# Hybrid layer: gated recurrence, causal attention and SwiGLU feed-forward

A Trainium2 kernel in Tile, and a series of changes to it. Each change is traced through the code, then its result is given.

The kernel computes one layer over 256 tokens: a gated recurrence and a causal attention branch are mixed by sigmoid gates, projected, normalized, passed through a gated feed-forward block and normalized again. `stage` loads a weight tile into `wraw`, or every fourth one into `late` from the feed-forward loop on, and splits it into a high and a low part in `whi` and `wlo`, or in two slots of `big` for the loads marked `held`. `fetch` stages ahead of use, so that up to four split tiles are ready when one is popped for TensorE. For the down projection, a seven-product scheme needs sums of weight quarters; `sum_weights` builds them by DMAs from GpSimd in the DRAM tiles of `mixed_weights`, each DMA held back by a dummy add into `mark` of an element given as `behind`. Most activations live in the twelve 8 KiB slots of `big`; `klp` and `hd2` are closed by `scan.close()` before `late` and `gate` open. Waits between engines and DMAs follow from the tracked reads and writes of each tile.

## The inputs

The reference program's inputs, by name, type and shape:

~~~text
x: float32 [1, 256, 1024]
w_in: float32 [1, 1024, 9216]
lb_logits: float32 [2, 1024]
hgrn_norm_w: float32 [1, 1024]
w_branch_a: float32 [1, 1024, 1024]
w_branch_b: float32 [1, 1024, 1024]
b_gate: float32 [1, 2048]
w_out: float32 [1, 1024, 1024]
ln1_w: float32 [1, 1024]
ln1_b: float32 [1, 1024]
w_ffn_in: float32 [1, 1024, 5632]
w_ffn_down: float32 [1, 2816, 1024]
ln2_w: float32 [1, 1024]
ln2_b: float32 [1, 1024]
~~~

## The kernel

This version passes the check below.

~~~python
import math
from contextlib import ExitStack
import numpy as np
import concourse.bass as bass
import concourse.tile as tile
from concourse import mybir
from concourse._compat import with_exitstack
F32 = mybir.dt.float32
F32R = mybir.dt.float32r
U32 = mybir.dt.uint32
AF = mybir.ActivationFunctionType
ALU = mybir.AluOpType
PSUM = bass.MemoryType.PSUM
P = 128
T = 256
NT = T // P
D = 1024
KC = D // P
H = 8
FF = 2816
NF = FF // P
LEVELS = 7
ALPHA = 2.0 ** 0.25
LN_EPS = 1e-5
RMS_EPS = 1e-6
SCALE = P ** -0.5
NEG = -1e30
LOOKAHEAD = 3
WARM = 7
EARLY = 4
HOLD_IN = 2
KQ = 8
KW = 16
PRODUCTS = (11, "u1", "u2", "u3", 22, "u4", 21)
SUMS = (("u1", 11), ("u3", 12), ("u1", 12, "add"), ("u3", 22, "add"),
        ("u2", "u1"), ("u2", 22, "add"), ("u4", "u2"), ("u4", 21, "add"))
C_COS = 0
C_SIN = C_COS + T
C_CAUSAL = C_SIN + T
C_MASK = C_CAUSAL + 3 * P
C_END = C_MASK + LEVELS * P
ORDER = np.concatenate([np.arange(P), np.arange(T - 1, P - 1, -1)])
def shape_constants():
    c = np.zeros((P, C_END), np.float32)
    i = np.arange(P)
    c[:, C_CAUSAL:C_CAUSAL + P] = np.where(i[None, :] <= i[:, None], 0.0, NEG)
    c[:, C_CAUSAL + 2 * P:C_MASK] = np.where(i[None, :] >= i[:, None], 0.0, NEG)
    half = P // 2
    inv = np.float32(10000.0) ** (-np.arange(half, dtype=np.float32) / np.float32(half))
    ang = np.arange(T, dtype=np.float32)[:, None] * inv.astype(np.float32)[None, :]
    cos = np.cos(ang.astype(np.float64)).astype(np.float32)[ORDER].T
    sin = np.sin(ang.astype(np.float64)).astype(np.float32)[ORDER].T
    c[:, C_COS:C_COS + T] = np.concatenate([cos, cos], 0)
    c[:, C_SIN:C_SIN + T] = np.concatenate([-sin, sin], 0)
    for l in range(LEVELS):
        n = 2 ** l
        b, r = i >> (l + 1), (i >> l) & 1
        m = (b[:, None, None, None] == np.arange(64 // n)[None, :, None, None]) & \
            (r[:, None, None, None] == np.arange(2)[None, None, :, None]) & np.ones((1, 1, 1, n), bool)
        c[:, C_MASK + l * P:C_MASK + (l + 1) * P] = m.reshape(P, P)
    return np.concatenate([np.eye(P, dtype=np.float32), c], 1)
def plan():
    blocks, steps = [], []
    def block(*key):
        if key not in blocks:
            blocks.append(key)
        return blocks.index(key)
    def add(w, k0, kn, c0, n, held=False):
        steps.append((block(w, k0, kn, c0 if isinstance(c0, tuple) else (c0,), n), kn, held))
    def quarter(k0, b):
        i, j = divmod(b, 10)
        return block("w_ffn_down", k0 + (i - 1) * KQ // 2, KQ // 2, ((j - 1) * 512,), 512)
    def feat(w, c0, n):
        for c in range(c0, c0 + n, 256):
            add(w, 0, 8, c, 256)
    def tok(w, c0, n):
        for c in range(c0, c0 + n, 512):
            add(w, 0, 4, c, 512)
            add(w, 4, 4, c, 512)
    tok("w_in", 1024, 512)
    feat("w_in", 1536, 512)
    feat("w_in", 0, 1024)
    tok("w_in", 2048, 1024)
    feat("w_in", 3072, 1024)
    feat("w_in", 8192, 1024)
    feat("w_in", 7168, 1024)
    for c in range(2):
        feat("w_in", 5120 + c * 512, 512)
        feat("w_in", 4096 + c * 512, 512)
        tok("w_in", 6144 + c * 512, 512)
    feat("w_branch_a", 0, 1024)
    feat("w_branch_b", 0, 1024)
    for k in range(0, KC, 2):
        add("w_out", k, 2, 0, 1024)
    for j in range(0, EARLY, 2):
        for k in range(0, KC, 4):
            add("w_ffn_in", k, 4, (j * P, FF + j * P), 256, j < HOLD_IN)
    for j in range(EARLY, NF, 2):
        add("w_ffn_in", 0, 8, j * P, 256)
        add("w_ffn_in", 0, 8, FF + j * P, 256)
    for b in PRODUCTS:
        for k in range(0, KW, KQ):
            steps.append(((k, b) if isinstance(b, str) else quarter(k, b), KQ // 2, False))
    for k in range(KW, NF, 2):
        add("w_ffn_down", k, 2, 0, 1024)
    sums = [((k, op[0]), (k, op[1]) if isinstance(op[1], str) else quarter(k, op[1]), len(op) == 3)
            for op in SUMS for k in range(0, KW, KQ)]
    return blocks, steps, sums
@with_exitstack
def hybrid_layer_kernel(ctx: ExitStack, tc, x, xT, vecs, wts, ln1_w, ln1_b, ln2_w, ln2_b, consts, out):
    nc = tc.nc
    pool = lambda name, bufs, **kw: ctx.enter_context(tc.tile_pool(name=name, bufs=bufs, **kw))
    cp = pool("cp", 1)
    wraw = pool("wraw", 3)
    whi = pool("whi", 4)
    wlo = pool("wlo", 4)
    big = pool("big", 12)
    sm = pool("sm", 2)
    scan = ExitStack()
    klp = scan.enter_context(tc.tile_pool(name="klp", bufs=1))
    hd2 = scan.enter_context(tc.tile_pool(name="hd2", bufs=2))
    mm = pool("mm", 4, space=PSUM)
    aux = pool("aux", 4, space=PSUM)
    def slot(name, dt=F32):
        return big.tile([P, 2048], dt, tag="s8", name=name)
    def r32(ap):
        return ap.bitcast(F32)
    class Pair:
        def __init__(self, name):
            self.parts = [slot(f"{name}{i}", F32R).rearrange("p (k u t) -> p k u t", k=KC // 2, u=2)
                          for i in range(2)]
        def __getitem__(self, key):
            u, ks, ts = key
            if isinstance(ks, int):
                i, ks = divmod(ks, KC // 2)
            else:
                i, k0 = divmod(ks.start, KC // 2)
                ks = slice(k0, k0 + ks.stop - ks.start)
            return self.parts[i][:, ks, u, ts]
        def both(self, k):
            i, k = divmod(k, KC // 2)
            return self.parts[i][:, k, :, :]
    _, loads, sums = plan()
    mixed_weights = {}
    def source(at):
        if not isinstance(at, tuple):
            return wts[at]
        if at not in mixed_weights:
            mixed_weights[at] = tc.dram_tile([P, 2048], F32, name=f"{at[1]}_{at[0]}")
        return mixed_weights[at]
    ready = []
    state = {"next": 0}
    def split(dst_h, dst_l, src):
        nc.scalar.copy(dst_h, src)
        nc.vector.tensor_sub(dst_l, src, r32(dst_h))
    def ks_of(pieces):
        at = np.cumsum((0,) + tuple(pieces))
        return [slice(int(a), int(b)) for a, b in zip(at[:-1], at[1:])]
    def stage(pieces=None, eng=nc.vector):
        i = state["next"]
        if i >= len(loads):
            return
        state["next"] += 1
        at, k, held = loads[i]
        src = source(at).rearrange("p (k c) -> p k c", k=k)
        view = lambda z: z.rearrange("p (k c) -> p k c", k=k)
        home, tag = (late, "late") if state.get("four") and i % 4 == 0 else (wraw, "raw")
        raw = view(home.tile([P, 2048], F32, tag=tag, name=f"raw{i}"))
        if held:
            h, l = view(slot(f"wh{i}", F32R)), view(slot(f"wl{i}", F32R))
        else:
            h = view(whi.tile([P, 2048], F32R, tag="h", name=f"wh{i}"))
            l = view(wlo.tile([P, 2048], F32R, tag="l", name=f"wl{i}"))
        for ks in ks_of(pieces or (k,)):
            nc.sync.dma_start(raw[:, ks, :], src[:, ks, :])
            nc.scalar.copy(h[:, ks, :], raw[:, ks, :])
            yield
            eng.tensor_sub(l[:, ks, :], raw[:, ks, :], r32(h[:, ks, :]))
            yield
        ready.append((h, l))
    mark = cp.tile([P, 1], F32, tag="mark", name="mark")
    def sum_weights(behind):
        dst, src, add = sums.pop(0)
        tc.keep_in_program_order(nc.gpsimd.tensor_tensor(mark, behind, behind, op=ALU.add))
        more = dict(accum_op=ALU.add, max_dma_last_dim=2048) if add else {}
        tc.keep_in_program_order(nc.gpsimd.dma_start(source(dst), source(src), **more))
    def fetch(ahead=LOOKAHEAD):
        while state["next"] < len(loads) and len(ready) < 1 + ahead:
            list(stage())
        return ready.pop(0)
    def prefetch(n):
        for _ in range(n):
            list(stage())
    xTr = slot("xTr").rearrange("p (k t) -> p k t", k=KC)
    xTh = slot("xTh", F32R).rearrange("p (k t) -> p k t", k=KC)
    xTl = slot("xTl", F32R).rearrange("p (k t) -> p k t", k=KC)
    vec = cp.tile([P, 5 * H], F32, tag="vec", name="vec")
    ident = cp.tile([P, P], F32, tag="ident", name="ident")
    cst = klp.tile([P, C_END], F32, tag="cst", name="cst")
    causal = cst[:, C_CAUSAL:C_MASK]
    cos = cst[:, C_COS:C_COS + T]
    sin = cst[:, C_SIN:C_SIN + T]
    masks = cst[:, C_MASK:C_END].bitcast(U32).rearrange("p (l t) -> p l t", l=LEVELS)
    ones = klp.tile([P, P], F32R, tag="ones", name="ones")
    half = cp.tile([P, 4], F32, tag="half", name="half")
    nw = vec[:, 16:24]
    bg = vec[:, 24:40]
    lb = cp.tile([P, 2 * H], F32, tag="lb", name="lb")
    def lower_bounds():
        lbm = cp.tile([P, 4 * H], F32, tag="lbm", name="lbm")
        nc.vector.tensor_max(lbm[:, 0:H], vec[:, 0:H], vec[:, H:2 * H])
        nc.vector.tensor_sub(lbm[:, H:2 * H], vec[:, 0:H], lbm[:, 0:H])
        nc.vector.tensor_sub(lbm[:, 2 * H:3 * H], vec[:, H:2 * H], lbm[:, 0:H])
        lbe = cp.tile([P, 4 * H], F32, tag="lbe", name="lbe")
        nc.scalar.activation(lbe[:, 0:2 * H], lbm[:, H:3 * H], AF.Exp)
        nc.vector.tensor_add(lbe[:, 2 * H:3 * H], lbe[:, 0:H], lbe[:, H:2 * H])
        nc.vector.reciprocal(lbe[:, 3 * H:4 * H], lbe[:, 2 * H:3 * H])
        nc.vector.tensor_mul(lb[:, 0:H], lbe[:, 0:H], lbe[:, 3 * H:4 * H])
        nc.vector.tensor_scalar(lb[:, H:2 * H], lb[:, 0:H], -1.0, 1.0, op0=ALU.mult, op1=ALU.add)
    def feat_pair(name, ah=None, al=None):
        ah, al = (xTh, xTl) if ah is None else (ah, al)
        wh, wl = fetch()
        ps = mm.tile([P, 2, T], F32, tag="mm", name=name)
        for f in range(2):
            feat_steps(ps[:, f, :], wh, wl, f, ah, al, range(KC))
        return ps
    def feat_steps(ps, wh, wl, f, ah, al, ks, k0=0):
        wcol = slice(f * P, (f + 1) * P)
        for k in ks:
            kk = k0 + k
            nc.tensor.matmul(ps, wh[:, k, wcol], ah[:, kk, :], start=(kk == 0), stop=False)
            nc.tensor.matmul(ps, wh[:, k, wcol], al[:, kk, :], start=False, stop=False)
            nc.tensor.matmul(ps, wl[:, k, wcol], ah[:, kk, :], start=False, stop=(kk == KC - 1))
    def feat_first(pss, tiles):
        for q, (wh, wl) in enumerate(tiles):
            for k in range(4):
                for f, ps in enumerate(pss):
                    feat_steps(ps, wh, wl, f, xTh, xTl, (k,), 4 * q)
    def tok_chunk(name, evac):
        pss = [mm.tile([P, 512], F32, tag="mm", name=f"{name}_{t}") for t in range(NT)]
        for q in range(2):
            wh, wl = fetch()
            for t in range(NT):
                ts = slice(t * P, (t + 1) * P)
                for k in range(4):
                    kk = 4 * q + k
                    nc.tensor.matmul(pss[t], xTh[:, kk, ts], wh[:, k, :], start=(kk == 0), stop=False)
                    nc.tensor.matmul(pss[t], xTl[:, kk, ts], wh[:, k, :], start=False, stop=False)
                    nc.tensor.matmul(pss[t], xTh[:, kk, ts], wl[:, k, :], start=False, stop=(kk == KC - 1))
            yield
        for t in range(NT):
            evac(t, pss[t])
    halves = lambda z: z.rearrange("p (u h t) -> p u h t", u=NT, h=H)
    Fg, Kt, Qg = halves(slot("Fg")), halves(slot("Kt")), halves(slot("Qg"))
    by_half = lambda ps: ps.rearrange("p (u t) -> p u t", u=NT)
    def forget(h, ps):
        nc.scalar.activation(Kt[:, :, h, :], by_half(ps), AF.Sigmoid, scale=-1.0)
        nc.scalar.activation(Fg[:, :, h, :], by_half(ps), AF.Sigmoid)
        nc.vector.tensor_scalar(Fg[:, :, h, :], Fg[:, :, h, :], lb[:, H + h:H + h + 1], lb[:, h:h + 1],
                                op0=ALU.mult, op1=ALU.add)
    ET = mybir.EngineType
    with tc.manual_schedule(engines={ET.PE, ET.DVE, ET.Activation}):
        act = cp.tile([P, 2], F32, tag="act", name="act")
        nc.vector.memset(act, 0.0)
        nc.scalar.activation(act[:, 0:1], act[:, 1:2], AF.Exp)
        one = klp.tile([P, P], F32, tag="one", name="one")
        nc.vector.memset(one, 1.0)
        nc.scalar.copy(ones, one)
        warm = aux.tile([P, P], F32, tag="aux", name="warm")
        for _ in range(WARM):
            nc.tensor.matmul(warm, one, one, start=True, stop=True)
        nc.vector.memset(half, -0.5)
        for q in range(2):
            w = stage((1, 1, 1, 1))
            for k in range(4 * q, 4 * q + 4):
                nc.sync.dma_start(xTr[:, k, :], xT[:, k, :])
                split(xTh[:, k, :], xTl[:, k, :], xTr[:, k, :])
                next(w)
                next(w)
            list(w)
        nc.sync.dma_start(vec, vecs)
        hf0 = [aux.tile([P, T], F32, tag="aux", name=f"hf0{f}") for f in range(4)]
        feat_first(hf0, [ready.pop(0) for _ in range(2)])
        list(stage((4, 4)))
        lower_bounds()
        list(stage())
        for f in range(4):
            forget(f, hf0[f])
    for j in range(2, 4):
        ps = feat_pair(f"hf{j}")
        if j == 2:
            tc.keep_in_program_order(nc.sync.dma_start(ident, consts[:, :P]))
            tc.keep_in_program_order(nc.sync.dma_start(cst, consts[:, P:]))
        for f in range(2):
            forget(2 * j + f, ps[:, f, :])
    for j in range(4):
        ps = feat_pair(f"hq{j}")
        sg = hd2.tile([P, 2, T], F32, tag="sg", name=f"sgq{j}")
        nc.scalar.activation(sg, ps, AF.Sigmoid)
        for f in range(2):
            h = 2 * j + f
            nc.vector.scalar_tensor_tensor(Qg[:, :, h, :], by_half(ps[:, f, :]), lb[:, H + h:H + h + 1],
                                           by_half(sg[:, f, :]), op0=ALU.mult, op1=ALU.mult)
    hv = slot("hv").rearrange("p (t d) -> p t d", t=NT)
    hgs = slot("hgs").rearrange("p (h t) -> p h t", h=H)
    yah = slot("yah", F32R).rearrange("p (h t) -> p h t", h=H)
    yal = slot("yal", F32R).rearrange("p (h t) -> p h t", h=H)
    def free_view(ap, offset, dims):
        return bass.AP(ap.tensor, ap.offset + offset, [ap.ap[0]] + dims)
    def earlier(z, n, h0=0, nh=H):
        return free_view(z, h0 * P, [[P, nh], [2 * n, 64 // n], [H * P + n, NT], [1, n]])
    def later(z, n, h0=0, nh=H):
        return free_view(z, h0 * P + n, [[P, nh], [2 * n, 64 // n], [H * P - n, NT], [1, n]])
    def hgrn_steps():
        Qt, SD = halves(slot("Qt")), halves(slot("SD"))
        Tt = slot("Tt")
        nc.vector.tensor_mul(Qt, Qg, Fg)
        kq, kqh, kql = slot("kq"), slot("kqh", F32R), slot("kql", F32R)
        flat = lambda z: z.rearrange("p u h t -> p (u h t)")
        nc.vector.tensor_mul(kq, flat(Kt), flat(Qg))
        nc.scalar.copy(kqh, kq)
        nc.vector.tensor_sub(kql, kq, r32(kqh))
        for g in range(4):
            ps = aux.tile([P, 4, P], F32, tag="aux", name=f"sd{g}")
            cs = slice(g * 512, (g + 1) * 512)
            row = ps.rearrange("p h t -> p (h t)")
            nc.tensor.matmul(row, ones, kqh[:, cs], start=True, stop=False)
            nc.tensor.matmul(row, ones, kql[:, cs], start=False, stop=True)
            nc.vector.tensor_tensor(SD[:, g // 2, 4 * (g % 2):4 * (g % 2) + 4, :], ps,
                                    ident[:, None, :].to_broadcast([P, 4, P]), op=ALU.mult)
        yield
        tot, size = Fg, NT * H * P
        off = 0
        for l in range(LEVELS):
            n = 2 ** l
            nb = 64 // n
            KL = klp.tile([P, H, P], F32, tag="kl", name=f"kl{l}")
            nc.scalar.copy(KL.rearrange("p h (b u i) -> p h b u i", u=NT, i=n), earlier(Kt, n))
            for g in range(2):
                ps = aux.tile([P, 4, P], F32, tag="aux", name=f"sc{l}_{g}")
                for a in range(4):
                    h = 4 * g + a
                    nc.tensor.matmul(ps[:, a, :], KL[:, h, :], later(Qt, n, h, 1), start=True, stop=True)
                m = masks[:, l, :].rearrange("p (b u i) -> p b u i", u=NT, i=n)
                nc.vector.copy_predicated(later(SD, n, 4 * g, 4),
                                          m[:, None, :, :, :].to_broadcast([P, 4, nb, NT, n]),
                                          ps.rearrange("p a (b u i) -> p a b u i", u=NT, i=n))
            first = free_view(tot, 0, [[2, H * nb], [size // NT + 1, NT], [0, n]])
            second = free_view(tot, 1, [[2, H * nb], [size // NT - 1, NT], [0, n]])
            flat = lambda z: z.rearrange("p h b u i -> p (h b) u i")
            nc.vector.tensor_mul(flat(later(Qt, n)), flat(later(Qt, n)), first)
            nc.vector.tensor_mul(flat(earlier(Kt, n)), flat(earlier(Kt, n)), second)
            if l < LEVELS - 1:
                nxt = Tt[:, off:off + size // 2]
                nc.vector.tensor_mul(nxt, free_view(tot, 0, [[2, size // 2]]), free_view(tot, 1, [[2, size // 2]]))
                off += size // 2
                tot, size = nxt, size // 2
            yield
        SL = klp.tile([P, H, P], F32, tag="kl", name="SL")
        for g in range(2):
            ps = aux.tile([P, 4, P], F32, tag="aux", name=f"sc7_{g}")
            for a in range(4):
                nc.tensor.matmul(ps[:, a, :], Kt[:, 0, 4 * g + a, :], Qt[:, 1, 4 * g + a, :], start=True, stop=True)
            nc.scalar.copy(SL[:, 4 * g:4 * g + 4, :], ps)
        yield
        on = slot("on").rearrange("p (t d) -> p t d", t=NT)
        for g in range(2):
            for u in range(NT):
                ps = aux.tile([P, 4, P], F32, tag="aux", name=f"o{g}{u}")
                for a in range(4):
                    h = 4 * g + a
                    hd = slice(h * P, (h + 1) * P)
                    if u == 1:
                        nc.tensor.matmul(ps[:, a, :], SL[:, h, :], hv[:, 0, hd], start=True, stop=False)
                    nc.tensor.matmul(ps[:, a, :], SD[:, u, h, :], hv[:, u, hd], start=(u == 0), stop=True)
                sq = hd2.tile([P, 4, P], F32, tag="sg", name=f"sq{g}{u}")
                nc.scalar.activation(sq, ps, AF.Square)
                st = sm.tile([P, 12], F32, tag="ost", name=f"ost{g}{u}")
                nc.vector.reduce_sum(st[:, 0:4], sq, axis=mybir.AxisListType.X)
                nc.vector.tensor_scalar(st[:, 4:8], st[:, 0:4], 1.0 / P, RMS_EPS, op0=ALU.mult, op1=ALU.add)
                nc.gpsimd.tensor_tensor(st[:, 8:12], st[:, 4:8], half, op=ALU.pow)
                dst = on[:, u, g * 512:(g + 1) * 512].rearrange("p (a d) -> p a d", a=4)
                nc.vector.tensor_tensor(dst, ps, st[:, 8:12, None].to_broadcast([P, 4, P]), op=ALU.mult)
            yield
            for j in range(2):
                h0 = 4 * g + 2 * j
                pt = aux.tile([P, 2, T], F32, tag="aux", name=f"ot{g}{j}")
                for a in range(2):
                    for u in range(NT):
                        hd = slice((h0 + a) * P, (h0 + a + 1) * P)
                        nc.tensor.transpose(pt[:, a, u * P:(u + 1) * P], on[:, u, hd], ident)
                ya = hd2.tile([P, 2, T], F32, tag="sg", name=f"ya{g}{j}")
                nc.vector.tensor_mul(ya, pt, hgs[:, h0:h0 + 2, :])
                split(yah[:, h0:h0 + 2, :], yal[:, h0:h0 + 2, :], ya)
        yield
    class Steps:
        def __init__(self):
            self.gens = []
        def step(self, n=1):
            for _ in range(n):
                while self.gens:
                    try:
                        next(self.gens[0])
                        break
                    except StopIteration:
                        self.gens.pop(0)
        def drain(self):
            while self.gens:
                self.step()
    side = Steps()
    side.gens.append(hgrn_steps())
    side.step()
    for c in range(2):
        for _ in tok_chunk(f"hi{c}", lambda t, ps: nc.scalar.copy(hv[:, t, c * 512:(c + 1) * 512], ps)):
            side.step()
    for j in range(4):
        ps = feat_pair(f"hg{j}")
        sg = hd2.tile([P, 2, T], F32, tag="sg", name=f"sgg{j}")
        nc.scalar.activation(sg, ps, AF.Sigmoid)
        for f in range(2):
            h = 2 * j + f
            nc.vector.scalar_tensor_tensor(hgs[:, h, :], ps[:, f, :], nw[:, h:h + 1], sg[:, f, :],
                                           op0=ALU.mult, op1=ALU.mult)
        side.step()
    def gates(name, b0):
        g = slot(name).rearrange("p (c t) -> p c t", c=KC)
        for j in range(4):
            ps = feat_pair(f"{name}{j}")
            for f in range(2):
                c = 2 * j + f
                nc.scalar.activation(g[:, c, :], ps[:, f, :], AF.Sigmoid, bias=bg[:, b0 + c:b0 + c + 1])
            sum_weights(g[:, 2 * j, 0:1])
            side.step()
        return g
    gb = gates("gb", KC)
    ga = gates("ga", 0)
    side.drain()
    qT = slot("qT").rearrange("p (h t) -> p h t", h=H)
    kT = slot("kT").rearrange("p (h t) -> p h t", h=H)
    mv = slot("mv").rearrange("p (t d) -> p t d", t=NT)
    ybh = slot("ybh", F32R).rearrange("p (h t) -> p h t", h=H)
    ybl = slot("ybl", F32R).rearrange("p (h t) -> p h t", h=H)
    def rope_pair(nm, dst, j):
        ps = feat_pair(f"m{nm}{j}")
        hs = slice(2 * j, 2 * j + 2)
        bc = lambda z: z[:, None, :].to_broadcast([P, 2, T])
        tmp = hd2.tile([P, 2, T], F32, tag="sg", name=f"rt{nm}{j}")
        nc.scalar.copy(tmp[0:64], ps[64:P])
        nc.scalar.copy(tmp[64:P], ps[0:64])
        nc.vector.tensor_mul(dst[:, hs, :], ps, bc(cos))
        nc.gpsimd.tensor_mul(tmp, tmp, bc(sin))
        nc.gpsimd.tensor_add(dst[:, hs, :], dst[:, hs, :], tmp)
        sum_weights(tmp[:, 0, 0:1])
    def moba_head(h):
        ps = aux.tile([P, 3 * P], F32, tag="aux", name=f"s{h}")
        nc.tensor.matmul(ps[:, 0:P], qT[:, h, 0:P], kT[:, h, 0:P], start=True, stop=True)
        nc.tensor.matmul(ps[:, P:3 * P], qT[:, h, P:T], kT[:, h, :], start=True, stop=True)
        s = hd2.tile([P, 3 * P], F32, tag="ms", name=f"ms{h}")
        st = sm.tile([P, 8], F32, tag="st", name=f"st{h}")
        nc.vector.tensor_tensor(s, ps, causal, op=ALU.add)
        nc.vector.reduce_max(st[:, 0:1], s[:, 0:P], axis=mybir.AxisListType.X)
        nc.vector.reduce_max(st[:, 1:2], s[:, P:3 * P], axis=mybir.AxisListType.X)
        nc.vector.tensor_scalar(st[:, 2:4], st[:, 0:2], -SCALE, None, op0=ALU.mult)
        p = s
        nc.scalar.activation(p[:, 0:P], s[:, 0:P], AF.Exp, bias=st[:, 2:3], scale=SCALE, accum_out=st[:, 4:5])
        nc.scalar.activation(p[:, P:3 * P], s[:, P:3 * P], AF.Exp, bias=st[:, 3:4], scale=SCALE, accum_out=st[:, 5:6])
        nc.vector.reciprocal(st[:, 6:8], st[:, 4:6])
        nc.vector.tensor_scalar(p[:, 0:P], p[:, 0:P], st[:, 6:7], None, op0=ALU.mult)
        nc.vector.tensor_scalar(p[:, P:3 * P], p[:, P:3 * P], st[:, 7:8], None, op0=ALU.mult)
        yield
        pt = aux.tile([P, 3 * P], F32, tag="aux", name=f"pt{h}")
        for b in range(3):
            nc.tensor.transpose(pt[:, b * P:(b + 1) * P], p[:, b * P:(b + 1) * P], ident)
        pT = hd2.tile([P, 3 * P], F32, tag="pT", name=f"pT{h}")
        nc.scalar.copy(pT, pt)
        hd = slice(h * P, (h + 1) * P)
        po = aux.tile([P, T], F32, tag="aux", name=f"po{h}")
        nc.tensor.matmul(po, mv[:, 0, hd], pT[:, 0:T], start=True, stop=False)
        nc.tensor.matmul(po[:, P:T], mv[:, 1, hd], pT[:, 2 * P:3 * P], start=False, stop=True)
        split(ybh[:, h, :], ybl[:, h, :], po)
        yield
    def moba_heads(h0):
        heads = [moba_head(h) for h in range(h0, h0 + 4)]
        next(heads[0])
        for i in range(4):
            if i < 3:
                next(heads[i + 1])
            next(heads[i])
            yield
    for c in range(2):
        for j in range(2 * c, 2 * c + 2):
            rope_pair("k", kT, j)
            side.step()
        for j in range(2 * c, 2 * c + 2):
            rope_pair("q", qT, j)
            side.step()
        for _ in tok_chunk(f"mv{c}", lambda t, ps: nc.scalar.copy(mv[:, t, c * 512:(c + 1) * 512], ps)):
            side.step()
        side.gens.append(moba_heads(4 * c))
    for j in range(4):
        side.step()
        ps = feat_pair(f"za{j}", yah, yal)
        cs = slice(2 * j, 2 * j + 2)
        nc.vector.tensor_mul(ga[:, cs, :], ps, ga[:, cs, :])
    side.drain()
    scan.close()
    late = pool("late", 1)
    gate = pool("gate", 1)
    mTh = slot("mTh", F32R).rearrange("p (k t) -> p k t", k=KC)
    mTl = slot("mTl", F32R).rearrange("p (k t) -> p k t", k=KC)
    for j in range(4):
        ps = feat_pair(f"zb{j}", ybh, ybl)
        cs = slice(2 * j, 2 * j + 2)
        nc.vector.tensor_mul(gb[:, cs, :], ps, gb[:, cs, :])
        nc.vector.tensor_add(ga[:, cs, :], ga[:, cs, :], gb[:, cs, :])
        split(mTh[:, cs, :], mTl[:, cs, :], ga[:, cs, :])
    def bcast(name, w, b):
        t = slot(name).rearrange("p (a d) -> p a d", a=2)
        nc.gpsimd.dma_start(t[:, 0, :], w[0].partition_broadcast(P))
        nc.gpsimd.dma_start(t[:, 1, :], b[0].partition_broadcast(P))
        return t
    def rows_pass(parts, lhs, t, tiles, ktot, onto=False):
        ts = slice(t * P, (t + 1) * P)
        lh, ll = lhs
        for ps, n0 in parts:
            ns = slice(n0, n0 + ps.shape[1])
            for k0, wh, wl in tiles:
                for k in range(2):
                    kk = k0 + k
                    go = dict(skip_group_check=onto)
                    nc.tensor.matmul(ps, lh(kk)[:, ts], wh[:, k, ns], start=(kk == 0), stop=False, **go)
                    nc.tensor.matmul(ps, lh(kk)[:, ts], wl[:, k, ns], start=False, stop=False, **go)
                    nc.tensor.matmul(ps, ll(kk)[:, ts], wh[:, k, ns], start=False, stop=(kk == ktot - 1), **go)
    def layer_norm(name, t, parts, res, wb, r, store=None, made=()):
        stats = sm.tile([P, len(parts), 6], F32, tag="bst", name=f"{name}s{t}")
        for i, (ps, n0) in enumerate(parts):
            ns = slice(n0, n0 + ps.shape[1])
            if n0 // 512 in made:
                nc.vector.tensor_add(r[:, ns], r[:, ns], ps)
            else:
                nc.vector.scalar_tensor_tensor(r[:, ns], res[:, ns], ALPHA, ps, op0=ALU.mult, op1=ALU.add)
            nc.vector.bn_stats(stats[:, i, :], r[:, ns])
        ag = sm.tile([P, 4], F32, tag="bag", name=f"{name}a{t}")
        nc.vector.bn_aggr(ag[:, 0:2], stats)
        nc.vector.tensor_scalar(ag[:, 2:3], ag[:, 1:2], LN_EPS, None, op0=ALU.add)
        nc.gpsimd.tensor_tensor(ag[:, 3:4], ag[:, 2:3], half[:, 0:1], op=ALU.pow)
        halves = [slice(0, 512), slice(512, D)]
        for ns in halves:
            nc.vector.scalar_tensor_tensor(r[:, ns], r[:, ns], ag[:, 0:1], wb[:, 0, ns],
                                           op0=ALU.subtract, op1=ALU.mult)
        for ns in halves:
            nc.vector.scalar_tensor_tensor(r[:, ns], r[:, ns], ag[:, 3:4], wb[:, 1, ns],
                                           op0=ALU.mult, op1=ALU.add)
            if store is not None:
                nc.sync.dma_start(store[:, ns], r[:, ns])
    def row_parts(name, widths, n0=0):
        parts = []
        for i, (p, w) in enumerate(widths):
            parts.append((p.tile([P, w], F32, tag="aux" if p is aux else "mm", name=f"{name}{i}"), n0))
            n0 += w
        return parts
    xr = slot("xr").rearrange("p (t d) -> p t d", t=NT)
    nc.gpsimd.dma_start(xr, x.rearrange("(t p) d -> p t d", p=P))
    wb1 = bcast("wb1", ln1_w, ln1_b)
    x1 = slot("x1").rearrange("p (t d) -> p t d", t=NT)
    x1p = Pair("x1p")
    ah, al = [], []
    def more_a():
        i = len(ah)
        ah.append(slot(f"ah{i}", F32R).rearrange("p (k t) -> p k t", k=KC))
        al.append(slot(f"al{i}", F32R).rearrange("p (k t) -> p k t", k=KC))
    more_a()
    araw = [slot("araw0").rearrange("p (k t) -> p k t", k=KC)]
    def norm1(t):
        layer_norm("n1", t, pss[t], xr[:, t, :], wb1, x1[:, t, :])
    def norm1_transpose(t):
        ts = slice(t * P, (t + 1) * P)
        for g in range(2):
            ps = mm.tile([P, 4, P], F32, tag="mm", name=f"x1t{t}{g}")
            for a in range(4):
                k = 4 * g + a
                nc.tensor.transpose(ps[:, a, :], x1[:, t, k * P:(k + 1) * P], ident)
            ks = slice(4 * g, 4 * g + 4)
            split(x1p[0, ks, ts], x1p[1, ks, ts], ps)
    class FfnEarly:
        def __init__(self, t, j, first, second):
            self.t, self.j, self.w = t, j, (first, second)
            self.ts = slice(t * P, (t + 1) * P)
            self.ps = mm.tile([P, 2, 256], F32, tag="mm", name=f"fe{j}{t}")
        def product(self, q):
            (wh, wl), ps, ts = self.w[q], self.ps, self.ts
            for k in range(4):
                kk = 4 * q + k
                nc.tensor.matmul(ps, x1p[0, kk, ts], wh[:, k, :], start=(kk == 0), stop=False)
                nc.tensor.matmul(ps, x1p[1, kk, ts], wh[:, k, :], start=False, stop=False)
                nc.tensor.matmul(ps, x1p[0, kk, ts], wl[:, k, :], start=False, stop=(kk == KC - 1))
        def silu(self):
            self.sg = gate.tile([P, 256], F32, tag=f"sg{self.j % 4}", name=f"se{self.j}{self.t}")
            nc.scalar.activation(self.sg, self.ps[:, 0, :], AF.Silu)
            nc.vector.tensor_mul(self.sg, self.sg, self.ps[:, 1, :])
        def transpose(self):
            pt = aux.tile([P, 2, P], F32, tag="aux", name=f"fet{self.j}{self.t}")
            for a in range(2):
                nc.tensor.transpose(pt[:, a, :], self.sg[:, a * P:(a + 1) * P], ident)
            js = slice(self.j, self.j + 2)
            nc.scalar.copy(araw[0][:, js, self.ts], pt)
            if self.t == 0:
                split(ah[0][:, js, self.ts], al[0][:, js, self.ts], pt)
    lhs = (lambda kk: mTh[:, kk, :], lambda kk: mTl[:, kk, :])
    pss = [row_parts(f"wo{t}", [(aux, 512)] * 2) for t in range(NT)]
    with tc.manual_schedule(engines={ET.PE, ET.DVE, ET.Activation}):
        tiles = [(2 * q,) + fetch(0) for q in range(4)]
        for q in range(4):
            rows_pass(pss[0], lhs, 0, tiles[q:q + 1], KC)
        prefetch(2)
        norm1(0)
        for q in range(4):
            if q == 3:
                norm1_transpose(0)
            rows_pass(pss[1], lhs, 1, tiles[q:q + 1], KC)
            if q < 2:
                prefetch(1)
        early = [ready.pop(0) for _ in range(4)]
        e = [[FfnEarly(t, 2 * i, *early[2 * i:2 * i + 2]) for i in range(2)] for t in range(NT)]
        e[0][0].product(0)
        e[0][0].product(1)
        norm1(1)
        e[0][0].silu()
        e[0][1].product(0)
        norm1_transpose(1)
        prefetch(2)
        e[0][1].product(1)
        e[0][1].silu()
        e[1][0].product(0)
        e[1][0].product(1)
        e[0][0].transpose()
        e[0][1].transpose()
        e[1][0].silu()
        e[1][1].product(0)
        e[1][1].product(1)
        e[1][0].transpose()
    e[1][1].silu()
    e[1][1].transpose()
    def wide_pair(name, p, tag):
        wh, wl = fetch()
        pss = []
        for f in range(2):
            ps = p.tile([P, 2, T], F32, tag=tag, name=f"{name}{f}")
            wcol = slice(f * P, (f + 1) * P)
            for k in range(KC):
                nc.tensor.matmul(ps, wh[:, k, wcol], x1p.both(k), start=(k == 0), stop=False)
                nc.tensor.matmul(ps[:, 0, :], wl[:, k, wcol], x1p[0, k, slice(0, T)],
                                 start=False, stop=(k == KC - 1))
            pss.append(ps)
        return pss
    kept = gate.tile([P, 2, 512], F32, tag="kept", name="kept")
    unit = lambda z: z.rearrange("p (i k t) -> p i k t", i=4, k=KQ // 2)
    spare = []
    def mixed_a(n):
        if n == 0:
            spare.extend(unit(slot(f"s{x}", F32R)) for x in "hl")
            spare.append(unit(gate.tile([P, 2048], F32R, tag="sb", name="sb")))
        a = lambda t, k: araw[n][:, k:k + KQ // 2, t * P:(t + 1) * P]
        s = kept.rearrange("p i (k t) -> p i k t", k=KQ // 2)
        nc.vector.tensor_sub(s[:, 0], a(1, 0), a(1, 4))
        nc.vector.tensor_sub(s[:, 1], a(0, 0), a(1, 0))
        for m in range(2):
            split(difference(n, m, 0), difference(n, m, 1), s[:, m])
        yield
        nc.vector.tensor_sub(s[:, 0], a(0, 0), s[:, 0])
        nc.vector.tensor_sub(s[:, 1], a(0, 4), s[:, 0])
        for m in range(2):
            split(difference(n, m + 2, 0), difference(n, m + 2, 1), s[:, m])
        yield
    def difference(n, m, part):
        if m == 0:
            return (ah, al)[part][n][:, 0:KQ // 2, P:T]
        if n == 0:
            return spare[part][:, m]
        return spare[part][:, 0] if m == 1 else spare[2][:, 2 * part + m - 2]
    state["four"] = True
    room = slot("room").rearrange("p (i f t) -> p i f t", i=4, f=2)
    for j in range(EARLY, NF, 2):
        n = j // 2 % 2
        both = []
        if j in (KQ, KW):
            mixing = mixed_a(j // KQ - 1)
        for i, (nm, p, tag) in enumerate([("g", mm, "mm"), ("u", aux, "aux")]):
            pss = wide_pair(f"f{nm}{j}", p, tag)
            s = room[:, 2 * i + n, :, :]
            for f, ps in enumerate(pss):
                nc.scalar.copy(s[:, f, :], ps[:, 1, :])
                nc.vector.tensor_add(s[:, f, :], ps[:, 0, :], s[:, f, :])
            if i == 0:
                nc.scalar.activation(s, s, AF.Silu)
            both.append(s)
            if j in (KQ, KW):
                next(mixing)
        i, k = divmod(j, KC)
        if i == len(ah):
            more_a()
        if j == KQ:
            araw.append(slot("araw1").rearrange("p (k t) -> p k t", k=KC))
        a = araw[i][:, k:k + 2, :] if j < KW else both[0]
        nc.vector.tensor_mul(a, both[0], both[1])
        ts = slice(0, P) if j < KW and k < KQ // 2 else slice(0, T)
        split(ah[i][:, k:k + 2, ts], al[i][:, k:k + 2, ts], a[:, :, ts])
    pss = [row_parts("wd0", [(aux, 512)] * 2), row_parts("wd1", [(aux, 512), (aux, 256), (mm, 256)])]
    lhs = (lambda kk: ah[kk // KC][:, kk % KC, :], lambda kk: al[kk // KC][:, kk % KC, :])
    def quad_product(n, parts, n0=0):
        go = dict(skip_group_check=n > 4)
        for i in range(KW // KQ):
            wh, wl = fetch()
            plain = lambda t, k: [z[i][:, k:k + KQ // 2, t * P:(t + 1) * P] for z in (ah, al)]
            mixed = lambda m: [difference(i, m, part) for part in range(2)]
            lh, ll = (plain(0, 0), mixed(0), mixed(2), mixed(1), mixed(3), plain(1, 4), plain(0, 4))[n]
            for ps, p0 in parts:
                ns = slice(p0 - n0, p0 - n0 + ps.shape[1])
                for k in range(KQ // 2):
                    end = n < 5 and i == KW // KQ - 1 and k == KQ // 2 - 1
                    nc.tensor.matmul(ps, lh[:, k, :], wh[:, k, ns], start=n < 5 and i + k == 0, stop=False, **go)
                    nc.tensor.matmul(ps, lh[:, k, :], wl[:, k, ns], start=False, stop=False, **go)
                    nc.tensor.matmul(ps, ll[:, k, :], wh[:, k, ns], start=False, stop=end, **go)
    lo, hi = slice(0, 512), slice(512, D)
    wb2 = bcast("wb2", ln2_w, ln2_b)
    p, f, g = kept[:, 0, :], kept[:, 1, :], room[:, 0, :, :].rearrange("p f t -> p (f t)")
    quad_product(0, pss[0][:1])
    nc.scalar.copy(p, pss[0][0][0])
    quad_product(1, pss[1][1:], 512)
    for ps, p0 in pss[1][1:]:
        nc.scalar.copy(f[:, p0 - 512:p0 - 512 + ps.shape[1]], ps)
    px = mm.tile([P, 512], F32, tag="mm", name="px")
    quad_product(2, [(px, 0)])
    nc.vector.tensor_sub(p, p, px)
    quad_product(3, pss[1][:1])
    nc.scalar.copy(g, pss[1][0][0])
    quad_product(4, pss[0][1:], 512)
    quad_product(5, pss[1][:1])
    quad_product(6, pss[0][:1])
    nc.vector.tensor_sub(f, f, p)
    nc.vector.tensor_add(g, g, p)
    for t, ns, piece, op in ((0, hi, f, ALU.add), (1, lo, p, ALU.add), (1, hi, g, ALU.subtract)):
        nc.vector.scalar_tensor_tensor(x1[:, t, ns], x1[:, t, ns], ALPHA, piece, op0=ALU.mult, op1=op)
    tiles = []
    for k in range(KW, NF, 2):
        tiles.append((k,) + fetch())
        rows_pass(pss[0], lhs, 0, tiles[-1:], NF, True)
    layer_norm("n2", 0, pss[0], x1[:, 0, :], wb2, x1[:, 0, :], store=out[0:P, :], made=(1,))
    with tc.manual_schedule(engines={ET.PE}):
        rows_pass(pss[1], lhs, 1, tiles, NF, True)
    layer_norm("n2", 1, pss[1], x1[:, 1, :], wb2, x1[:, 1, :], store=out[P:T, :], made=(0, 1))
_INS = ['x', 'xT', 'vecs', 'wts', 'ln1_w', 'ln1_b', 'ln2_w', 'ln2_b', 'consts']
def kernel(**inputs):
    import concourse.bacc as _bacc
    from concourse.bass_utils import run_bass_kernel_spmd as _run
    given = {name: np.asarray(a) for name, a in inputs.items()}
    x = given['x'][0][ORDER]
    given['x'] = x
    given['xT'] = x.T.reshape(KC, P, T).transpose(1, 0, 2)
    given['vecs'] = np.concatenate([given[n].reshape(-1, P) for n in ('lb_logits', 'hgrn_norm_w', 'b_gate')]).T
    given['consts'] = shape_constants()
    given['wts'] = np.stack([
        np.concatenate([given[w][0][k0 * P:(k0 + kn) * P, c:c + n] for c in c0], 1)
        .reshape(kn, P, -1).transpose(1, 0, 2).reshape(P, -1)
        for w, k0, kn, c0, n in plan()[0]])
    nc = _bacc.Bacc("TRN2", target_bir_lowering=False, num_devices=1)
    arrays, args = {}, []
    for name in _INS:
        a = np.ascontiguousarray(given[name])
        arrays[f"in_{name}_dram"] = a
        args.append(nc.dram_tensor(f"in_{name}_dram", a.shape, mybir.dt.from_np(a.dtype), kind="ExternalInput").ap())
    args.append(nc.dram_tensor("out_0_dram", (T, D), F32, kind="ExternalOutput").ap())
    with tile.TileContext(nc, schedule_with_timeline_sim=True) as tc:
        hybrid_layer_kernel(tc, *args)
    r = _run(nc, [arrays], core_ids=[0])
    got = np.empty((1, T, D), np.float32)
    got[0, ORDER] = r.results[0]["out_0_dram"]
    return got
~~~

## The check

Each version is built for the chip and then run in the instruction-level simulator with its race detector on. The run must end, and the outputs must be finite and agree with the reference within bounds. A version can fail by a data race (a PSUM bank conflict among them), a semaphore race, a deadlock, NaN or inf, wrong values, a read of memory that it has not written, or a refusal by the build. The simulator fills memory that was never written with NaN and refuses most reads of bytes that still belong to an earlier tile. Tile gives a tile its slot at its first write; tiles of one tag take their slots in the order in which the code first writes them, while other ready work may be reordered; a deadlock over slots is found when the kernel is built.

## Change 1, to the kernel above

~~~diff
--- before.py
+++ after.py
@@ -444,18 +444,17 @@
         ps = feat_pair(f"m{nm}{j}")
         hs = slice(2 * j, 2 * j + 2)
         bc = lambda z: z[:, None, :].to_broadcast([P, 2, T])
-        tmp = hd2.tile([P, 2, T], F32, tag="sg", name=f"rt{nm}{j}")
+        tmp = sm.tile([P, 2, T], F32, tag="sg", name=f"rt{nm}{j}")
         nc.scalar.copy(tmp[0:64], ps[64:P])
         nc.scalar.copy(tmp[64:P], ps[0:64])
         nc.vector.tensor_mul(dst[:, hs, :], ps, bc(cos))
         nc.gpsimd.tensor_mul(tmp, tmp, bc(sin))
         nc.gpsimd.tensor_add(dst[:, hs, :], dst[:, hs, :], tmp)
-        sum_weights(tmp[:, 0, 0:1])
     def moba_head(h):
         ps = aux.tile([P, 3 * P], F32, tag="aux", name=f"s{h}")
         nc.tensor.matmul(ps[:, 0:P], qT[:, h, 0:P], kT[:, h, 0:P], start=True, stop=True)
         nc.tensor.matmul(ps[:, P:3 * P], qT[:, h, P:T], kT[:, h, :], start=True, stop=True)
-        s = hd2.tile([P, 3 * P], F32, tag="ms", name=f"ms{h}")
+        s = sm.tile([P, 3 * P], F32, tag="ms", name=f"ms{h}")
         st = sm.tile([P, 8], F32, tag="st", name=f"st{h}")
         nc.vector.tensor_tensor(s, ps, causal, op=ALU.add)
         nc.vector.reduce_max(st[:, 0:1], s[:, 0:P], axis=mybir.AxisListType.X)
@@ -471,7 +470,7 @@
         pt = aux.tile([P, 3 * P], F32, tag="aux", name=f"pt{h}")
         for b in range(3):
             nc.tensor.transpose(pt[:, b * P:(b + 1) * P], p[:, b * P:(b + 1) * P], ident)
-        pT = hd2.tile([P, 3 * P], F32, tag="pT", name=f"pT{h}")
+        pT = sm.tile([P, 3 * P], F32, tag="pT", name=f"pT{h}")
         nc.scalar.copy(pT, pt)
         hd = slice(h * P, (h + 1) * P)
         po = aux.tile([P, T], F32, tag="aux", name=f"po{h}")
@@ -683,6 +682,8 @@
     for j in range(EARLY, NF, 2):
         n = j // 2 % 2
         both = []
+        for _ in range(2 if sums and j > EARLY else 0):
+            sum_weights(room[:, 1 - n, 0, 0:1])
         if j in (KQ, KW):
             mixing = mixed_a(j // KQ - 1)
         for i, (nm, p, tag) in enumerate([("g", mm, "mm"), ("u", aux, "aux")]):
~~~

The change allocates the rope `tmp`, `s` and `pT` tiles from `sm` instead of `hd2`, and issues the second eight `sum_weights` calls in the feed-forward loop instead of `rope_pair`. Two things are to be checked: whether every sum into `mixed_weights` is issued before `stage` reads its destination, and whether `sm` fits in SBUF beside the pools open with it, `late` and `gate` included.

`sums` holds 16 entries: eight operations for two values of `k`. `gates` still pops eight, and the loop pops two each at `j` = 6, 8, 10 and 12, behind the half of `room` filled one iteration earlier. The loop consumes loads 52 to 69, and `fetch` stages three past the one it returns. Load 72, the first `u1` tile, is therefore staged by the second `wide_pair` of `j` = 20, after every sum.

`sm` keeps two buffers per tag. It gains `sg` at 2 KiB, `ms` at 1.5 KiB and `pT` at 1.5 KiB, which is 10 KiB per partition. `sgq`, `sq`, `ya` and `sgg` still need 4 KiB in `hd2`. Beside it stand `wraw` 24, `whi` 32, `wlo` 32, `big` 96, `klp` 12 and `sm` 10: 206 KiB without `cp` and the small tiles of `sm`. The Trainium skill's SBUF page gives about 208 KiB usable, so `hd2` has no room.

`late` (8) and `gate` (14) would overflow too, at 216 KiB with `sm`, but they open only after `scan.close()`, so `hd2` is met first.

Verdict: the build refuses it.

Result: the version was refused by the build.

~~~text
ValueError: Not enough space for pool "hd2" with 4 kb per partition, max_allocated=0 in MemoryType.SB. There was 0.34375 kb per partition left
  Pool allocated at kernel.py:121
  line 775, in kernel: hybrid_layer_kernel(tc, *args)
~~~

## Change 2, to the kernel above

~~~diff
--- before.py
+++ after.py
@@ -373,7 +373,7 @@
                     if u == 1:
                         nc.tensor.matmul(ps[:, a, :], SL[:, h, :], hv[:, 0, hd], start=True, stop=False)
                     nc.tensor.matmul(ps[:, a, :], SD[:, u, h, :], hv[:, u, hd], start=(u == 0), stop=True)
-                sq = hd2.tile([P, 4, P], F32, tag="sg", name=f"sq{g}{u}")
+                sq = sm.tile([P, 4, P], F32, tag="sg", name=f"sq{g}{u}")
                 nc.scalar.activation(sq, ps, AF.Square)
                 st = sm.tile([P, 12], F32, tag="ost", name=f"ost{g}{u}")
                 nc.vector.reduce_sum(st[:, 0:4], sq, axis=mybir.AxisListType.X)
@@ -389,7 +389,7 @@
                     for u in range(NT):
                         hd = slice((h0 + a) * P, (h0 + a + 1) * P)
                         nc.tensor.transpose(pt[:, a, u * P:(u + 1) * P], on[:, u, hd], ident)
-                ya = hd2.tile([P, 2, T], F32, tag="sg", name=f"ya{g}{j}")
+                ya = sm.tile([P, 2, T], F32, tag="sg", name=f"ya{g}{j}")
                 nc.vector.tensor_mul(ya, pt, hgs[:, h0:h0 + 2, :])
                 split(yah[:, h0:h0 + 2, :], yal[:, h0:h0 + 2, :], ya)
         yield
@@ -415,7 +415,7 @@
             side.step()
     for j in range(4):
         ps = feat_pair(f"hg{j}")
-        sg = hd2.tile([P, 2, T], F32, tag="sg", name=f"sgg{j}")
+        sg = sm.tile([P, 2, T], F32, tag="sg", name=f"sgg{j}")
         nc.scalar.activation(sg, ps, AF.Sigmoid)
         for f in range(2):
             h = 2 * j + f
@@ -429,7 +429,6 @@
             for f in range(2):
                 c = 2 * j + f
                 nc.scalar.activation(g[:, c, :], ps[:, f, :], AF.Sigmoid, bias=bg[:, b0 + c:b0 + c + 1])
-            sum_weights(g[:, 2 * j, 0:1])
             side.step()
         return g
     gb = gates("gb", KC)
@@ -450,7 +449,6 @@
         nc.vector.tensor_mul(dst[:, hs, :], ps, bc(cos))
         nc.gpsimd.tensor_mul(tmp, tmp, bc(sin))
         nc.gpsimd.tensor_add(dst[:, hs, :], dst[:, hs, :], tmp)
-        sum_weights(tmp[:, 0, 0:1])
     def moba_head(h):
         ps = aux.tile([P, 3 * P], F32, tag="aux", name=f"s{h}")
         nc.tensor.matmul(ps[:, 0:P], qT[:, h, 0:P], kT[:, h, 0:P], start=True, stop=True)
@@ -683,6 +681,8 @@
     for j in range(EARLY, NF, 2):
         n = j // 2 % 2
         both = []
+        for _ in range(2 if sums and j > EARLY else 0):
+            sum_weights(room[:, 1 - n, 0, 0:1])
         if j in (KQ, KW):
             mixing = mixed_a(j // KQ - 1)
         for i, (nm, p, tag) in enumerate([("g", mm, "mm"), ("u", aux, "aux")]):
~~~

The change allocates `sq`, `ya` and the `sgg` tiles from `sm` instead of `hd2`, and issues all sixteen `sum_weights` calls in the feed-forward loop, two per iteration after the first. Two things are to be checked: whether `sm` fits in SBUF beside `late`, `gate` and the other open pools, and whether all sixteen sums are issued before `stage` loads the `mixed_weights` tiles they write.

`sm` has two buffers per tag and stays open from before `klp` and `hd2` to the end. Its new tag `sg` holds `[P, 4, P]` or `[P, 2, T]` floats, 2 KiB, so `sm` grows by 4 KiB per partition. `hd2` does not shrink: `sgq` and the rope `tmp` still use its own `sg`, and `ms` and `pT` remain, giving 2 × (2 + 1.5 + 1.5) = 10 KiB. With `wraw` 24, `whi` 32, `wlo` 32, `big` 96, `klp` 12 and `sm` 4 that makes 210 KiB, before `cp` and the small tiles. The Trainium skill's SBUF page gives about 208 KiB usable, so `hd2` cannot be placed. `late` and `gate`, 22 KiB, would also make 210 with `sm`, but they open after `scan.close()`, so `hd2` fails first.

The loop issues two sums at each of `j` = 6 to 20, eight iterations, sixteen in all. Load 72, the first of `mixed_weights`, is staged by the second `wide_pair` of `j` = 20, below the last two calls. The order of the sums holds; the space does not.

Verdict: the build refuses it.

Result: the version was refused by the build.

~~~text
ValueError: Not enough space for pool "hd2" with 10 kb per partition, max_allocated=0 in MemoryType.SB. There was 6.34375 kb per partition left
  Pool allocated at kernel.py:121
  line 774, in kernel: hybrid_layer_kernel(tc, *args)
~~~

## Change 3, to the kernel above

~~~diff
--- before.py
+++ after.py
@@ -450,7 +450,6 @@
         nc.vector.tensor_mul(dst[:, hs, :], ps, bc(cos))
         nc.gpsimd.tensor_mul(tmp, tmp, bc(sin))
         nc.gpsimd.tensor_add(dst[:, hs, :], dst[:, hs, :], tmp)
-        sum_weights(tmp[:, 0, 0:1])
     def moba_head(h):
         ps = aux.tile([P, 3 * P], F32, tag="aux", name=f"s{h}")
         nc.tensor.matmul(ps[:, 0:P], qT[:, h, 0:P], kT[:, h, 0:P], start=True, stop=True)
@@ -683,6 +682,8 @@
     for j in range(EARLY, NF, 2):
         n = j // 2 % 2
         both = []
+        for _ in range(2 if sums and j > EARLY else 0):
+            sum_weights(room[:, n, 0, 0:1])
         if j in (KQ, KW):
             mixing = mixed_a(j // KQ - 1)
         for i, (nm, p, tag) in enumerate([("g", mm, "mm"), ("u", aux, "aux")]):
~~~

The change takes the `sum_weights` call out of `rope_pair` and issues two per iteration in the feed-forward loop after the first until `sums` is empty, each behind an element of `room[:, n]`. Two things are to be checked: whether `sums` is empty before `stage` first loads a tile of `mixed_weights`, and whether the element of `room` that each call reads has been written by then.

`gates` pops eight of the 16 entries of `sums`, and the loop pops two each at `j` = 6, 8, 10 and 12. Each `fetch` in the loop leaves three loads staged past the one it returns, and the loop consumes loads 52 to 69. Load 72, the first `u1` tile, is staged while `j` = 20 fetches load 69. `sums` is empty long before that.

At `j` = 4, `n` is 0, and `s = room[:, 2 * i + n, :, :]` covers `room[:, 0]` and `room[:, 2]`. At `j` = 6, `n` is 1, and the calls stand above both `wide_pair` calls. They read `room[:, 1, 0, 0:1]`, whose first write is the `nc.scalar.copy` further down the same iteration.

`room` got its slot of `big` at the write in `j` = 4, from a finished tile such as `xr`, last read in `norm1(1)`. Quarter 1 has not been overwritten, so those bytes still belong to the earlier tile, and the simulator refuses the read. A chip would put a stale number into `mark`, which is only ever a destination, and the output would not change.

Verdict: it reads memory that it has not written, or goes out of bounds.

Result: the version read memory that it had not written, or went out of bounds.

~~~text
RuntimeError: Attempt to read data for sbuf tensor room_3406 (id: 282) accessed memory that's potentially conflicting with
  - xr_3063 (line 125, id: 244)
~~~

## Change 4, to the kernel above

~~~diff
--- before.py
+++ after.py
@@ -450,7 +450,6 @@
         nc.vector.tensor_mul(dst[:, hs, :], ps, bc(cos))
         nc.gpsimd.tensor_mul(tmp, tmp, bc(sin))
         nc.gpsimd.tensor_add(dst[:, hs, :], dst[:, hs, :], tmp)
-        sum_weights(tmp[:, 0, 0:1])
     def moba_head(h):
         ps = aux.tile([P, 3 * P], F32, tag="aux", name=f"s{h}")
         nc.tensor.matmul(ps[:, 0:P], qT[:, h, 0:P], kT[:, h, 0:P], start=True, stop=True)
@@ -683,6 +682,8 @@
     for j in range(EARLY, NF, 2):
         n = j // 2 % 2
         both = []
+        for _ in range(2 if sums and j > EARLY else 0):
+            sum_weights(room[:, 1 - n, 0, 0:1])
         if j in (KQ, KW):
             mixing = mixed_a(j // KQ - 1)
         for i, (nm, p, tag) in enumerate([("g", mm, "mm"), ("u", aux, "aux")]):
~~~

The change takes the `sum_weights` call out of `rope_pair` and issues two per iteration in the feed-forward loop after the first until `sums` is empty, each behind an element of `room[:, 1 - n]`. Two things are to be checked: whether the element of `room` that each call reads has been written by then, and whether `sums` is empty before `stage` first loads a tile of `mixed_weights`.

At `j` = 4, `n` is 0 and no call is made; the iteration writes `room[:, 0]` through `nc.scalar.copy`, `nc.vector.tensor_add` and the Silu. At `j` = 6, `n` is 1 and the calls read `room[:, 0, 0, 0:1]`. At `j` = 8 they read `room[:, 1]`, written at `j` = 6; at 10 `room[:, 0]`, written at 8; at 12 `room[:, 1]`, written at 10. Every element read was written one iteration before, and the next write to that quarter comes below the calls.

`gates` pops eight of the 16 entries, which finish `u1` and `u3`. Four iterations with two calls pop the other eight, which build `u2` from `u1` and `u4` from `u2`, so `sums` is empty at the top of `j` = 12. The loop consumes loads 52 to 69, and `fetch` stages three past the one it returns, so load 72, the first `u1` tile, is staged in the second `wide_pair` of `j` = 20. The DMA that loads a mixed tile thus follows all sums in the program, and the shared DRAM tile makes it wait for the sums that write that tile.

Verdict: it passes the check.

Result: the version passed the check.

## Change 5, to the kernel above

~~~diff
--- before.py
+++ after.py
@@ -450,7 +450,6 @@
         nc.vector.tensor_mul(dst[:, hs, :], ps, bc(cos))
         nc.gpsimd.tensor_mul(tmp, tmp, bc(sin))
         nc.gpsimd.tensor_add(dst[:, hs, :], dst[:, hs, :], tmp)
-        sum_weights(tmp[:, 0, 0:1])
     def moba_head(h):
         ps = aux.tile([P, 3 * P], F32, tag="aux", name=f"s{h}")
         nc.tensor.matmul(ps[:, 0:P], qT[:, h, 0:P], kT[:, h, 0:P], start=True, stop=True)
~~~

The change removes the `sum_weights` call at the end of `rope_pair` and leaves the one in `gates` as it is. Two things are to be checked: whether the remaining calls work through every entry of `sums`, and whether each `mixed_weights` tile that `stage` loads for `quad_product` has been written in full before the load.

`sums` has 16 entries, eight operations of `SUMS` for `k` = 0 and 8, and each `sum_weights` call pops one. `gates` runs twice with four calls each, eight in all; the eight calls of `rope_pair`, four for `"k"` and four for `"q"`, are gone. Half of the list is never popped.

The entries popped are the copies into `u1` and `u3` and the additions `("u1", 12, "add")` and `("u3", 22, "add")`, for both `k`. Those four tiles are complete. Still in the list are the copy of `u1` into `u2`, the copy of `u2` into `u4`, and the additions to both, so `u2` and `u4` have no writer.

`PRODUCTS` puts the first `u2` tile at load 74. When `quad_product(0)` fetches load 71, `fetch` stages three past it. `source` finds no entry for `(0, "u2")`, makes a new `dram_tile`, and `nc.sync.dma_start` reads all 128 × 2048 elements of it. Memory never written holds NaN, so the whole tile is NaN.

Verdict: it produces NaN or inf.

Result: the version produced NaN or inf.

~~~text
NonfiniteError: u2_0_4299 has 262144 nan elements, 100%
~~~
